# A change to a kernel

A Trainium2 kernel in Tile. Each change is traced through the code before it is run; then its result is given, and at the end why.

## The inputs

From the reference program:

~~~python
D_MODEL = 1024
BATCH = 1
SEQ = 256
DEPTH = 2
N_MIXERS = 4
GROUP_WIDTH = D_MODEL // N_MIXERS
HEADS = 4
HEAD_DIM = GROUP_WIDTH // HEADS
CONV_WIDTH = 3
SGU_CHUNK = 128
GLA_KEY_DIM = HEAD_DIM // 2
GLA_GATE_RANK = 16
GLA_GATE_NORMALIZER = 16.0
LA_CHUNK = 16
D_FF = 2816
N_EXPERTS = 8
TOP_K = 2
D_FF_EXPERT = 3584
N_MOD = 6
N_DENSE_LAYERS = (DEPTH + 1) // 2
N_MOE_LAYERS = DEPTH // 2
EPS = 1e-6
PROJ_SIZES = (
    GROUP_WIDTH, GROUP_WIDTH, GROUP_WIDTH,
    GROUP_WIDTH, GROUP_WIDTH,
    HEADS * GLA_KEY_DIM, HEADS * GLA_KEY_DIM, GROUP_WIDTH,
    GLA_GATE_RANK, GROUP_WIDTH,
    GROUP_WIDTH, GROUP_WIDTH, GROUP_WIDTH, GROUP_WIDTH,
)
IN_PROJ_WIDTH = sum(PROJ_SIZES)
N_HEADS = 16
HEAD_DIM_2 = D_MODEL // N_HEADS
HD = N_HEADS * HEAD_DIM_2
ROT_DIM = HEAD_DIM_2 // 4
ROPE_THETA = 500000.0
Q_BLOCK = 128
N_KV_GROUPS = 2
HEADS_PER_GROUP = N_HEADS // N_KV_GROUPS
CMP_LEN = 32
CMP_STRIDE = 16
CMP_HIDDEN = 256
SLC_LEN = 64
SLC_TOPK = 16
WIN = 512
def setup_inputs(seed=0):
    out = dict(first_inputs(seed))
    for name, value in second_inputs(seed + 1).items():
        if name != "x":
            out[name + "_2"] = value
    return out
def setup_inputs(seed=0):
    import zlib
    import numpy as np
    out = dict(_drawn_inputs(seed))
    spreads = {}
    factors = {'norm_ffn_g': 3.015,
     'sgu_norm_g': 8.0,
     'sgu_b': 8.0,
     'gla_b_gate': 5.515,
     'gla_norm_g': 7.513,
     'hgrn_lower_bounds': 3.35,
     'hgrn_norm_g': 8.0,
     'a_norm_2': 4.768,
     'a_b_f_2': 2.891,
     'a_q_gain_2': 8.0,
     'a_k_gain_2': 7.142,
     'kv_norm_2': 8.0,
     'kc_pe_2': 22.148,
     'vc_pe_2': 63.003,
     'kc_gain_2': 8.0,
     'ks_gain_2': 8.0,
     'kw_gain_2': 8.0,
     'b_norm_2': 8.0,
     'b_b_gate_2': 46.884,
     'b_q_gain_2': 8.0,
     'f_norm_2': 2.698,
     'f_conv_b_2': 5.654}
    for name, (base, spread) in spreads.items():
        noise = np.random.default_rng([zlib.crc32(name.encode()), seed]).standard_normal(out[name].shape)
        drawn = base * np.exp(spread * noise) if base else spread * noise
        out[name] = jnp.asarray(drawn.astype(out[name].dtype))
    for name, factor in factors.items():
        out[name] = (out[name] * factor).astype(out[name].dtype)
    return out
~~~

## The kernel

This version passes the check below. Parts that the changes do not touch are left out, as marked.

~~~python
from contextlib import ExitStack, contextmanager
import numpy as np
import concourse.bass as bass
import concourse.tile as tile
from concourse import mybir
from concourse._compat import with_exitstack
FT = mybir.dt.float32
FR = mybir.dt.float32r
BF = mybir.dt.bfloat16
I32 = mybir.dt.int32
U32 = mybir.dt.uint32
AF = mybir.ActivationFunctionType
OP = mybir.AluOpType
AX = mybir.AxisListType
P = 128
T = 256
D = 1024
NE = 8
# ... lines 19 to 32 left out
        self.at, self.parts, self.n, self.early = {}, [], 0, 0
# ... lines 34 to 38 left out
        self.at[name] = (self.n, a.shape[1])
# ... lines 40 to 42 left out
        return np.ascontiguousarray(np.concatenate(self.parts, 1).astype(np.float32, copy=False))
# ... lines 44 to 129 left out
    rows = np.concatenate([np.arange(512), 512 + _PAIRS, 768 + _PAIRS])
# ... lines 131 to 163 left out
class Stream:
# ... lines 165 to 170 left out
        self.held = 0
        self.across, self.AHEAD, self.pinned = False, -1, 0
        self.lent, self.other, self.until = [], [], 0
    def lend(self, tiles):
        self.lent += tiles
        self.load(self.held + self.RAW)
    def add(self, ap, halves=True):
# ... lines 178 to 192 left out
    def split_to(self, n, pool=False):
        n = min(n, self.SPLIT - self.pinned) - sum(self.across <= self.units[h // 2][1] for h in range(self.used, self.cut))
        while n > 0 and self.cut < 2 * len(self.units):
            u, h = divmod(self.cut, 2)
            if self.units[u][1]:
# ... lines 198 to 201 left out
                hi = self.splitp.tile([P, 1024], FR, name="hi", tag="hi")
                lo = self.splitp.tile([P, 1024], FR, name="lo", tag="lo")
# ... lines 204 to 212 left out
        for _ in range(2):
# ... lines 214 to 222 left out
        before, self.AHEAD = self.AHEAD, -1
# ... lines 224 to 243 left out
class Core:
# ... lines 245 to 253 left out
        self.part = ExitStack()
        self.mine = self.part.enter_context(tc.tile_pool(name="first", bufs=1, side="right"))
        self.psum = pool("psum", bufs=8, space=bass.MemoryType.PSUM)
# ... lines 257 to 271 left out
        ps = self.ps("warm")
        for _ in range(n):
# ... lines 274 to 282 left out
    def ps(self, name="ps"):
        self.names += 1
        return self.psum.tile([P, 512], FT, name=f"{name}{self.names}", tag="ps")
    def w(self, shape, name, dtype=FT, bufs=1):
        self.names += 1
        n = 4 * int(np.prod(shape[1:]))
        tag = next(t for t in self.classes if t >= n)
        if self.own and tag == 4096:
            return self.own.pool.tile(shape, dtype, name=f"{name}_{self.names}", tag="own", bufs=5)
        return self.work.tile(shape, dtype, name=f"{name}_{self.names}", tag=f"c{tag}", bufs=self.classes[tag])
# ... lines 293 to 299 left out
    def aside(self, shape, name, dtype, tag):
        if self.own:
            return self.w(shape, name, dtype)
        self.names += 1
        return self.nrm.tile(shape, dtype, name=f"{name}{self.names}", tag=tag, bufs=2)
    def phase(self, name, side="left", **classes):
        self.shut()
        self.open = ExitStack()
        self.classes = {int(k[1:]): n for k, n in classes.items()}
        self.work = self.open.enter_context(self.tc.tile_pool(name=name, bufs=1, reuse_waits="tile", side=side))
    def col(self, cols, sb, name, shape=None):
# ... lines 311 to 313 left out
    def cc(self, name):
        return self.col(self.kc, self.consts, name)
# ... lines 316 to 322 left out
    def split_of(self, src, shape, tag, hi_eng="v", bufs=1):
        hi = self.w(shape, tag + "h", FR, bufs)
        lo = self.w(shape, tag + "l", FR, bufs)
        self.split_into(hi, lo, src, hi_eng)
        return hi, lo
    def split_into(self, hi, lo, src, hi_eng="v"):
        if hi_eng == "v":
            self.nc.vector.tensor_copy(hi, src)
        else:
            self.nc.scalar.copy(hi, src)
        self.nc.vector.tensor_tensor(lo, src, hi.bitcast(FT), op=OP.subtract)
# ... lines 334 to 350 left out
                self.nrm.tile([P, D], FT, name=f"xn{self.names}", tag="xn", bufs=2))
    def turn_rows(self, xn, c):
        ps = self.ps("tr").rearrange("p (k t) -> p k t", k=4)
        for k in range(4):
            self.nc.tensor.transpose(ps[:, k], xn[:, (4 * c + k) * P:(4 * c + k + 1) * P], self.cc("ident"))
        return ps
    def feat(self, tt, c, ps, gain, shift):
        nc, v = self.nc, self.nc.vector
        j = 4 * c
        hi, lo = (h[:, j:j + 4, tt * P:(tt + 1) * P] for h in self.hT)
# ... lines 361 to 370 left out
        late = c == 0 and shift is not None
# ... lines 372 to 381 left out
    def feats(self, gain, shift=None, early=False):
        def rows(tt, r, xn, n):
# ... lines 384 to 386 left out
            else:
                if tt and n:
                    self.nc.vector.tensor_scalar(xn[:, s], self.x[:, tt, s], r, None, op0=OP.mult)
                else:
                    self.nc.scalar.activation(xn[:, s], self.x[:, tt, s], AF.Copy, scale=r)
        return rows, lambda tt, c, ps: self.feat(tt, c, ps, gain, shift), early
    def summed(self, tt, row, n):
        st, xn = row
        s = slice(n * 512, (n + 1) * 512)
        self.nc.scalar.activation(xn[:, s], self.x[:, tt, s], AF.Square, accum_out=st[:, n:n + 1])
        if n == 0:
            self.nc.vector.tensor_scalar(st[:, 2:3], st[:, 0:1], 1.0 / D, EPS, op0=OP.mult, op1=OP.add)
    def scaled(self, tt, row, then):
        st, xn = row
        self.rms(st[:, 3:4], st[:, 1:2], 1.0 / D, st[:, 2:3])
        for n in range(2):
            then[0](tt, st[:, 3:4], xn, n)
    def normed(self, then):
        rows = [self.rows() for _ in range(2)]
        for tt in range(2):
            for n in range(2):
                self.summed(tt, rows[tt], n)
        for tt in range(2):
            self.scaled(tt, rows[tt], then)
        yield
        ps = [[self.turn_rows(xn, c) for c in range(2)] for _, xn in rows]
        yield
        for tt in range(2):
# ... lines 415 to 418 left out
    def close(self, acc, items, gate, then, gap=None):
        rows = [self.rows() for _ in range(2)] if then else None
        m = len(items) // 2
        rest = []
        for tt in range(2):
            for n in range(2):
                for i, (g, half, first, last) in enumerate(items):
# ... lines 426 to 429 left out
                if not then:
                    t, c = slice(tt * P, (tt + 1) * P), slice(n * 512, (n + 1) * 512)
# ... lines 432 to 459 left out
    def feat_mm(self, ps, half):
        hi, lo = self.hT
        wh, wl = (t.rearrange("p (k c) -> p k c", k=8) for t in half)
        for k in range(8):
            self.mm3(ps, (wh[:, k], wl[:, k]), (hi[:, k], lo[:, k]), k == 0, k == 7)
    def tok_half(self, tt):
        hi, lo = self.hT
# ... lines 467 to 470 left out
        s = slice(tt * P, (tt + 1) * P)
        for j in range(8):
            wh, wl = self.firsts[j // 4 * 2:][:2]
            self.mm3(self.first[tt][:, :256], (hi[:, j, s], lo[:, j, s]), (wh[:, j % 4], wl[:, j % 4]), j == 0, j == 7)
# ... lines 475 to 477 left out
        ps = self.ps("fu")
# ... lines 479 to 488 left out
    def tok_halves(self):
        hi, lo = self.hT
        ps = [self.ps("tu"), self.ps("tu")]
        for h in range(2):
# ... lines 493 to 495 left out
            for tt in range(2):
                for k in range(4):
                    j, s = 4 * h + k, slice(tt * P, (tt + 1) * P)
                    self.mm3(ps[tt][:, :256], (hi[:, j, s], lo[:, j, s]), (wh[:, k], wl[:, k]), j == 0, j == 7)
        return ps
    def narrow(self, ap, n, queue=None):
        raw = self.w([P, 8, n], "nw", FT, 1)
# ... lines 503 to 505 left out
    def narrow_mm(self, wt, n):
        hi, lo = self.hT
        ps = self.ps("nr")[:n, :T]
        for k in range(8):
            self.mm3(ps, (wt[0][:, k], wt[1][:, k]), (hi[:, k], lo[:, k]), k == 0, k == 7)
        return ps
    def down_half(self, acc, g, half, first, last, tt, n):
        s, c = slice(tt * P, (tt + 1) * P), slice(n * 512, (n + 1) * 512)
        self.mm3(acc[tt][n], (g[0][:, s], g[1][:, s]), (half[0][:, c], half[1][:, c]), first, last)
    def down(self, acc, g, half, first, last):
        for tt in range(2):
            for n in range(2):
                self.down_half(acc, g, half, first, last, tt, n)
    def setup(self):
        nc, a, keep = self.nc, self.a, self.keep
        self.kc, self.kv = constants(), vectors(SHAPES)
        self.x = keep.tile([P, 2, D], FT, name="x")
        self.consts = keep.tile([P, self.kc.n], FT, name="consts")
        self.vecs = keep.tile([P, self.kv.n], FT, name="vecs")
        self.tables(nc.scalar, True)
        nc.scalar.dma_start(self.x, a["x"].rearrange("(t p) d -> p t d", p=P))
        self.hT = (keep.tile([P, 8, T], FR, name="hTh"), keep.tile([P, 8, T], FR, name="hTl"))
# ... lines 528 to 532 left out
        self.eps = keep.tile([P, 1], FT, name="eps")
        self.cT = self.mine.tile([P, 8], FT, name="cT")
# ... lines 535 to 538 left out
        self.modc = self.mine.tile([P, 2, 48], FT, name="modc")
        self.gs = self.mine.tile([P, 2, 2, 8], FT, name="gs")
        nc.gpsimd.memset(self.eps, EPS)
    def tables(self, queue, early):
        for t, cols, n in ((self.vecs, self.kv, "vecs"), (self.consts, self.kc, "consts")):
            c = slice(cols.early) if early else slice(cols.early, cols.n)
            queue.dma_start(t[:, c], self.a[n][:, c])
    def setup_late(self):
        nc = self.nc
        names = ["aqgain", "akgain", "kcgain", "ksgain", "kwgain", "bqgain"] + [n + l for n in ("glag", "hgg") for l in "01"]
        self.gains = self.keep.tile([P, len(names)], FT, name="gains")
        for i, n in enumerate(names):
            nc.gpsimd.tensor_scalar(self.gains[:, i:i + 1], self.vv(n), -0.5, None, op0=OP.mult)
        self.gain = {n: self.gains[:, i:i + 1] for i, n in enumerate(names)}
        nc.gpsimd.tensor_copy(self.identb, self.cc("ident"))
        nc.gpsimd.tensor_copy(self.negb, self.cc("causneg"))
        nc.gpsimd.tensor_copy(self.placeb, self.cc("place"))
        nc.gpsimd.tensor_copy(self.oneb, self.cc("one"))
        nc.gpsimd.memset(self.zerob, 0.0)
    def ada(self, l, g):
        nc = self.nc
        ps = self.ps("ada")
# ... lines 561 to 572 left out
        nc.scalar.copy(row, ps)
        tr = self.ps("adt")
        for b in range(4):
            nc.tensor.transpose(tr[:, b * P:(b + 1) * P], row[:, b * P:(b + 1) * P], self.cc("ident"))
# ... lines 577 to 585 left out
        if g > 0:
# ... lines 587 to 589 left out
            for h in range(2):
                gp = self.ps("gate")
                nc.tensor.matmul(gp, self.cc("ident")[:, 32 * (j0 + h):32 * (j0 + h) + 1].to_broadcast([P, P]), row,
                                 start=True, stop=True)
                c = slice(h * 512, (h + 1) * 512)
# ... lines 595 to 608 left out
    def lower_bounds(self):
        nc = self.nc
        t = self.w([P, 3, 2], "lb")
        self.lb = self.mine.tile([P, 2, 2], FT, name="lbs")
# ... lines 613 to 625 left out
    def linear(self, q, scale, masks, k, la, v, gain, gated, out):
        nc, w = self.nc, self.w
        ve, m = nc.vector, nc.tensor.matmul
        nt = k.shape[1]
# ... lines 630 to 634 left out
        for i in range(nt):
            ve.tensor_tensor_scan(b[:, i], self.cc("reset"), la[:, i], 0.0, op0=OP.mult, op1=OP.add)
# ... lines 637 to 654 left out
        ps = self.ps("lt")
        for tt in range(2):
            for i in range(nt):
                o = (tt * nt + i) * P
                nc.tensor.transpose(ps[:, o:o + P], ku[:, i, tt * P:(tt + 1) * P], self.cc("ident"))
        nc.scalar.copy(kut.rearrange("p a f -> p (a f)"), ps[:, :2 * nt * P])
        ps = [self.ps("lsc") for _ in range(hg)]
        for tt in range(2):
            s = slice(tt * P, (tt + 1) * P)
            for i in range(nt):
                o = (tt * nt + i) * P
                for h in range(hg):
                    r = slice(h * kd, (h + 1) * kd)
                    m(ps[h][:, o:o + P], kk[r, i, s], qq[r, i, s], start=True, stop=True)
        sc = [t[:, i:i + 2 * nt] for t in [w([P, 4, P], "lsc") for _ in range(2)] for i in range(0, 4, 2 * nt)]
        for h in range(hg):
            ve.tensor_tensor(sc[h], ps[h][:, :2 * nt * P].rearrange("p (a i) -> p a i", i=P),
                             self.cc("chunk")[:, None, :].to_broadcast([P, 2 * nt, P]), op=OP.mult)
        vx = w([P, 2, 2, 256], "vx")
        for i in range(2):
            ve.tensor_scalar(vx[:, i], v, self.cc("parity")[:, i:i + 1], None, op0=OP.mult)
# ... lines 676 to 681 left out
        ve.tensor_tensor(dec.rearrange("p (a n) -> p a n", a=nt), b.rearrange("p a (n j) -> p a n j", j=16)[:, :, :, 15],
                         self.cc("reset")[:, None, :16].to_broadcast([P, nt, 16]), op=OP.mult)
        ps = [self.ps("lkv") for _ in range(4)]
        st = [w([P, 64, 16], "lst") for _ in range(nt)]
        for i in range(nt):
            for tt in range(2):
                o = (i * 2 + tt) * P
                for h in range(hg):
                    hh = i * hg + h
                    for r in range(4):
                        s = slice(32 * r, 32 * r + 32)
# ... lines 693 to 695 left out
        for i in range(nt):
            for r in range(4):
# ... lines 698 to 701 left out
                else:
                    nc.scalar.copy(o, s)
            self.names += 1
            d = self.mine.tile([P, 64, 16], FT, name=f"ldec{self.names}", tag="row", bufs=3)
            nc.scalar.copy(d, dec[:, None, i * 16:(i + 1) * 16].to_broadcast([P, 64, 16]))
            ve.tensor_tensor_scan(f2(st[i]), f2(d), f2(st[i]), 0.0, op0=OP.mult, op1=OP.add)
        yield
        po = self.ps("lo").rearrange("p (a t) -> p a t", a=2)
        m(f(po).rearrange("p (a b) -> p a b", a=4), self.zerob.to_broadcast([P, P]), self.identb[:, None, :].to_broadcast([P, 4, P]),
          start=True, stop=False)
        for tt in range(2):
            s = slice(tt * P, (tt + 1) * P)
# ... lines 714 to 718 left out
        for n in range(1, 16):
            s = slice(n * 16, (n + 1) * 16)
# ... lines 721 to 726 left out
        m(ms, self.cc("mean64"), f(sq), start=True, stop=True)
# ... lines 728 to 731 left out
        self.split_into(out[0], out[1], y)
        yield
    def mixers(self, l, fill):
        nc, v = self.nc, self.nc.vector
        yh = self.w([P, 8, T], "yh", FR)
        yl = self.w([P, 8, T], "yl", FR)
# ... lines 738 to 741 left out
        def tok(ps, tag):
            t = self.w([P, 2, 256], tag)
            for tt in range(2):
                nc.scalar.copy(t[:, tt], ps[tt][:, :256])
            return t
        def whole(ps, tag):
            t = self.w([P, 2, T], tag)
            nc.scalar.copy(t, ps)
            return t
        hi = tok(self.first, "hi_")
# ... lines 752 to 764 left out
        ps = unit()
# ... lines 766 to 775 left out
        g1 = self.linear(hq, 1.0, self.cc("halves"), kf, laf, hi, self.gain[f"hgg{l}"], sg, (yh[:, 6:8], yl[:, 6:8]))
        next(g1)
        ps = self.ps("la")
# ... lines 779 to 787 left out
        v.tensor_scalar(scq, self.cc("quarter"), 32 ** -0.5, None, op0=OP.mult)
# ... lines 789 to 791 left out
        ps = self.tok_unit()
# ... lines 793 to 795 left out
        for tt in range(2):
# ... lines 797 to 799 left out
        for tt in range(2):
# ... lines 801 to 806 left out
        ps = self.ps("sgm").rearrange("p (a t) -> p a t", a=2)
# ... lines 808 to 819 left out
        self.split_into(yh[:, 2:4], yl[:, 2:4], ys)
        ps = unit()
        v.tensor_tensor(z, ps, z, op=OP.mult)
# ... lines 823 to 830 left out
        ps = unit()
        v.tensor_tensor(cv, ps, cv, op=OP.mult)
        next(g2)
        self.split_into(yh[:, 0:2], yl[:, 0:2], cv)
        return yh, yl, g1, g2
    def mixer_weights(self, l, queue):
# ... lines 837 to 839 left out
        w = self.w([P, 4, P], "sguw", FT, 1)
        queue.dma_start(w, a["sgu_w"][l])
        g = self.w([P, 256], "sgug", FT, 1)
        queue.dma_start(g, a["sgu_g"][l:l + 1, :].partition_broadcast(P).rearrange("p a d -> p (a d)"))
        b = self.w([P, 2, P], "sgub", FT, 1)
# ... lines 845 to 847 left out
        nc.vector.tensor_tensor(w, w, self.cc("upto")[:, None, :].to_broadcast([P, 4, P]), op=OP.mult)
        yield next(wag), w, g, b
    def residual(self, acc, gate, tt, n, tmp, eng=None):
        v = self.nc.vector
        s = slice(n * 512, (n + 1) * 512)
# ... lines 853 to 857 left out
    def accs(self):
        return [[self.ps("acc") for _ in range(2)] for _ in range(2)]
    def project(self, y, gate, then, order=range(8), between=lambda: None, acc=None, gap=None, close=None):
        k0 = 8 - self.TAIL
        if acc is None:
            acc = self.accs()
            for i, k in enumerate(order[:k0]):
# ... lines 865 to 870 left out
    def gated_ffn(self, pair, fill, gate, then, hT=None, gap=None):
# ... lines 872 to 874 left out
        for j in range(n):
# ... lines 876 to 879 left out
            if j == n - 1:
                g.append(pair(j, a, b))
# ... lines 882 to 885 left out
            if j < n - 1:
                g.append(pair(j, a, b))
# ... lines 888 to 891 left out
        return self.close(acc, [(*t, False, i == 3) for i, t in enumerate(items)], gate, then, gap)
# ... lines 893 to 918 left out
    def routing(self, l, n):
        nc = self.nc
        gain, shift = self.gs[:, l, n], self.modc[:, l, 24 * n:24 * n + 8]
        rows = []
        for cols, name in ((gain, "gr"), (shift, "sr")):
            rows.append(self.w([P, D], name))
            self.spread(rows[-1], cols)
        bias, weight = self.w([P, 8], "rb"), self.w([P, 8, 8], "rw")
        ps = self.ps("rb")[:, :8]
        for k in range(8):
            nc.tensor.matmul(ps, shift[:, k:k + 1].to_broadcast([P, P]), self.router[:, k], start=k == 0, stop=k == 7)
        nc.scalar.copy(bias, ps)
        nc.gpsimd.tensor_tensor(weight, self.router, gain[:, :, None].to_broadcast([P, 8, 8]), op=OP.mult)
        return rows, weight, bias
    def close_routed(self, acc, items, gate, mod, _):
# ... lines 934 to 936 left out
        rows = [self.rows() for _ in range(2)]
        hs = [[t.rearrange("p a b -> p (a b)")[:, tt * D:(tt + 1) * D] for tt in range(2)] for t in self.hT]
        junk, lg = self.ps("sq"), self.ps("lg")
        logits, idx = self.w([P, 2, 8], "logit"), self.w([P, 2, 8], "idx", U32)
        self.routes = self.keep.tile([P, 64], FT, name="routes")
        self.top, self.rank = (self.routes[:, i:i + 16].rearrange("p (t e) -> p t e", t=2) for i in (0, 16))
        self.hot = self.routes[:, 32:].rearrange("p (t i e) -> p t i e", t=2, i=2)
        self.sel = self.keep.tile([P, 2, 8], BF, name="sel")
        def turn(tt, n):
            ps = self.turn_rows(self.x[:, tt], n)
            t = self.nrm.tile([P, 4, P], FT, name=f"xt{tt}{n}", tag="tf", bufs=2)
            nc.scalar.copy(t, ps)
            yield
            for k in range(4):
                m(lg[:, 8 * tt:8 * tt + 8], t[:, k], weight[:, 4 * n + k], start=n + k == 0, stop=n + k == 4)
            yield
# ... lines 953 to 956 left out
        def split(tt, n):
            s = slice(n * 512, (n + 1) * 512)
            self.split_into(hs[0][tt][:, s], hs[1][tt][:, s], rows[tt][1][:, s], "s")
        def scaled(tt):
            st, xn = rows[tt]
            self.rms(st[:, 3:4], st[:, 1:2], 1.0 / D, st[:, 2:3])
            for n in range(2):
                s = slice(n * 512, (n + 1) * 512)
                v.scalar_tensor_tensor(xn[:, s], xn[:, s], st[:, 3:4], shift[:, s], op0=OP.mult, op1=OP.add)
        turns = [turn(tt, n) for tt in range(2) for n in range(2)]
        for tt in range(2):
            st, xn = rows[tt]
            for n in range(2):
                s = slice(n * 512, (n + 1) * 512)
                for i, (g, half, first, last) in enumerate(items):
# ... lines 972 to 979 left out
                self.residual(acc, gate, tt, n, xn, v)
# ... lines 981 to 983 left out
                nc.gpsimd.tensor_tensor(xn[:, s], self.x[:, tt, s], gain[:, s], op=OP.mult)
# ... lines 985 to 989 left out
        self.late = [self.row(None) for _ in range(2)]
        for _ in turns[2]:
            pass
        self.warm(4)
        next(turns[3])
        self.warm(4)
        next(turns[3])
        self.warm(9)
        scaled(1)
        self.s.ahead(1, True)
        top(1)
# ... lines 1001 to 1009 stand in the diff
        m(ps[:, 8:16], self.placeb, self.sel[:, 1], start=False, stop=True)
# ... lines 1011 to 1017 stand in the diff
        nc, v = self.nc, self.nc.vector
        m = nc.tensor.matmul
        top, hot = self.top, self.hot.rearrange("p t i e -> p (t i) e")
        tw = self.w([P, 2, 4], "tw")
        v.tensor_tensor(tw[:, :, 0:2], top[:, :, 0:2], top[:, :, 0:1].to_broadcast([P, 2, 2]), op=OP.subtract)
        nc.scalar.activation(tw[:, :, 0:2], tw[:, :, 0:2], AF.Exp)
        v.tensor_tensor(tw[:, :, 2:3], tw[:, :, 0:1], tw[:, :, 1:2], op=OP.add)
        v.reciprocal(tw[:, :, 3:4], tw[:, :, 2:3])
        v.tensor_tensor(tw[:, :, 0:2], tw[:, :, 0:2], tw[:, :, 3:4].to_broadcast([P, 2, 2]), op=OP.mult)
        self.comb = self.w([P, 2, 8], "comb")
        for tt in range(2):
            v.tensor_scalar(self.comb[:, tt], hot[:, 2 * tt], tw[:, tt, 0:1], None, op0=OP.mult)
            v.scalar_tensor_tensor(self.comb[:, tt], hot[:, 2 * tt + 1], tw[:, tt, 1:2], self.comb[:, tt],
                                   op0=OP.mult, op1=OP.add)
        ps = self.ps("all")
        for tt in range(2):
            m(ps[:, 0:8], self.oneb.to_broadcast([P, P]), self.sel[:, tt], start=tt == 0, stop=tt == 1)
        most = self.w([P, 1], "most")
# ... lines 1036 to 1082 stand in the diff
            wh, wl = (t.rearrange("p (k c) -> p k c", k=2) for t in half())
            for k in range(2):
                j = 2 * q + k
                self.mm3(ps, (xg[0][:, j], xg[1][:, j]), (wh[:, k], wl[:, k]), j == 0, j == 7)
        return ps
    def chunk_gate(self, a, b):
        s = self.aside([P, 512], "es", FT, "xn")
        self.nc.scalar.activation(s, a, AF.Silu)
        self.nc.vector.tensor_tensor(s, b, s, op=OP.mult)
        return s
    def chunk_turn(self, s):
        ps = self.ps("et")
        for k in range(4):
            self.nc.tensor.transpose(ps[:, k * P:(k + 1) * P], s[:, k * P:(k + 1) * P], self.cc("ident"))
        hi, lo = self.w([P, 4, P], "egh", FR), self.w([P, 4, P], "egl", FR)
        f = lambda t: t.rearrange("p k t -> p (k t)")
        self.split_into(f(hi), f(lo), ps, "s")
        return hi, lo
# ... lines 1101 to 1105 left out
    def chunk_step(self, y, g, w, n, k, first, last):
        s = slice(n * 512, (n + 1) * 512)
        self.mm3(y[n], (g[0][:, k], g[1][:, k]), (w[0][:, s], w[1][:, s]), first and k == 0, last and k == 3)
    def scatter(self, y, pt, comb):
        nc, v = self.nc, self.nc.vector
        hi, lo = self.w([P, D], "yh", FR), self.w([P, D], "yl", FR)
        def split(*halves):
            parts = [slice(n * 512, (n + 1) * 512) for n in halves]
            for n, s in zip(halves, parts):
                v.tensor_tensor(y[n], y[n], self.gate[1, 2][:, s], op=OP.mult)
            for n, s in zip(halves, parts):
                nc.scalar.copy(hi[:, s], y[n])
            for n, s in zip(halves, parts):
                v.tensor_tensor(lo[:, s], y[n], hi[:, s].bitcast(FT), op=OP.subtract)
        def move(tt, n):
            s = slice(n * 512, (n + 1) * 512)
            ps = self.ps("sc")
            for i, t in enumerate((hi, lo)):
                nc.tensor.matmul(ps, pt[:, tt * P:(tt + 1) * P], t[:, s], start=i == 0, stop=i == 1)
            x = self.x[:, tt, s]
            v.scalar_tensor_tensor(x, ps, comb[tt], x, op0=OP.mult, op1=OP.add)
# ... lines 1127 to 1137 stand in the diff
        def finish():
            nonlocal y, moves
            e, c, g, p = prev
            if c == 0:
                y = [self.ps("y"), self.ps("y")]
            self.chunk_down(y, g, half, c == 0, c == 6)
            if c == 6:
                split, move = self.scatter(y, p, comb(e))
# ... lines 1146 to 1153 stand in the diff
                if pt is None:
                    pt = self.turn_places(pl)
                    self.weights()
                if prev:
                    prev = (prev[0], prev[1], self.chunk_turn(prev[2]), prev[3])
                b = self.chunk_mm(xg, half)
# ... lines 1160 to 1180 stand in the diff
        split, move = self.scatter(y, pt, comb(NE - 1))
        for k in range(4):
            self.chunk_step(y, g, w[k], 0, k, False, True)
        split(0)
        for k in range(4):
            self.chunk_step(y, g, w[k], 1, k, False, True)
            if k == 2:
                move(0, 0)
                self.s.ahead(1, True)
# ... lines 1190 to 1197 left out
    def over(self, hs):
        assert not self.s.other
        n = self.nc.values_load(self.most[0:1, 0:1], min_val=0, max_val=T)
        self.more.close()
        self.own = self.stack("over")
        with self.tc.If(n > P):
            with self.tc.For_i(0, NE, 1) as expert:
                self.overflow(expert, hs)
        self.own.close()
        self.own = None
    def overflow(self, e, hs):
        nc = self.nc
        rc = self.w([P, 2, 2], "rc")
        for i, t in enumerate((self.rank, self.comb)):
            for tt in range(2):
                nc.vector.tensor_copy(rc[:, i, tt:tt + 1], t[:, tt, bass.ds(e, 1)])
        col = lambda i: [rc[:, i, tt:tt + 1] for tt in range(2)]
        def halves(name, c):
            for i in range(4):
                raw = self.w([P, D], "oraw")
                nc.sync.dma_start(raw, self.a[name][bass.ds(e, 1), 2 * c + i // 2, :, i % 2 * D:(i % 2 + 1) * D]
# ... lines 1219 to 1225 stand in the diff
            a = self.chunk_mm(xg, halves("moe1", c).__next__)
            b = self.chunk_mm(xg, halves("moe3", c).__next__)
            self.chunk_down(y, self.chunk_turn(self.chunk_gate(a, b)), halves("moe2", c).__next__, c == 0, c == 6)
        split, move = self.scatter(y, pt, col(1))
        split(0, 1)
        for tt in range(2):
            for n in range(2):
                move(tt, n)
# ... lines 1234 to 1237 left out
    def inv_guess(self, y, ms):
        nc = self.nc
        t = self.w(list(y.shape), "ir")
# ... lines 1241 to 1248 left out
    def mean_norm(self, ps, gain, n=2 * T):
# ... lines 1250 to 1252 left out
    def mean_norm_in_two(self, ps, gain, n=2 * T):
# ... lines 1254 to 1258 left out
    def mean_norm_steps(self, ps, gain, n=2 * T):
# ... lines 1260 to 1262 left out
        nc.scalar.copy(o, ps[:, :n])
# ... lines 1264 to 1266 left out
        nc.tensor.matmul(ms[:, :n], self.cc("mean64"), sq, start=True, stop=True)
# ... lines 1268 to 1271 left out
        for i, g in enumerate(gains):
            c = slice(i * n // len(gains), (i + 1) * n // len(gains))
            nc.vector.scalar_tensor_tensor(o[:, c], o[:, c], g, sq[:, c], op0=OP.mult, op1=OP.mult)
        yield o
    def combined(self, fg, ag):
        nc, v = self.nc, self.nc.vector
        rows, junk = [], []
        then = self.feats(None, early=True)
        def half(tt, n, eng):
            s = slice(n * 512, (n + 1) * 512)
            eng.tensor_tensor(rows[tt][1][:, s], self.x[:, tt, s], fg[:, s], op=OP.mult)
        def square(tt, n, x):
            st, xn = rows[tt]
            s = slice(n * 512, (n + 1) * 512)
            nc.scalar.activation(junk[0], self.x[:, tt, s] if x else xn[:, s], AF.Square,
                                 accum_out=st[:, n:n + 1] if x else st[:, 2 + n:3 + n])
        def first(tt, n, eng):
            if not rows:
                rows.extend(self.rows() for _ in range(2))
                junk.append(self.ps("sq"))
# ... lines 1292 to 1294 left out
        def norm(tt):
            st, xn = rows[tt]
            self.names += 1
            e = self.nrm.tile([P, 4], FT, name=f"st{self.names}", tag="st", bufs=4)
# ... lines 1299 to 1303 left out
            for n in range(2):
                s = slice(n * 512, (n + 1) * 512)
                v.scalar_tensor_tensor(xn[:, s], xn[:, s], e[:, 2:3], ag[:, s], op0=OP.mult, op1=OP.mult)
        def second():
# ... lines 1308 to 1311 left out
            for _ in norm(0):
# ... lines 1313 to 1316 left out
            late = norm(1)
            next(late)
            rest = self.turned(0, rows[0][1], then)
            rest[0]()
            next(late, None)
# ... lines 1322 to 1331 left out
    def forgetting(self, last, next_norm):
# ... lines 1333 to 1337 left out
        def v_unit(u):
# ... lines 1339 to 1341 left out
            for tt in range(2):
                nc.scalar.copy(vt[:, tt, u * 256:(u + 1) * 256], ps[tt][:, :256])
# ... lines 1344 to 1363 left out
        hot = self.w([P, 16], "hot", FR)
        v.tensor_copy(hot, self.cc("hot"))
        cneg = self.w([P, T], "cneg", FR)
        lf, x, tmp = (self.w([48, T], n) for n in ("lf", "lfx", "lft"))
        nc.gpsimd.memset(cneg.bitcast(FT), 0.0)
# ... lines 1369 to 1373 left out
        v.tensor_tensor_scan(x, self.cc("one")[:48].to_broadcast([48, T]), lf, 0.0, op0=OP.mult, op1=OP.add)
        v.tensor_scalar(cneg[:48], x, -8.0, None, op0=OP.mult)
        v.scalar_tensor_tensor(cneg[32:48], x[32:48], -8.0, cneg[32:48].bitcast(FT), op0=OP.mult, op1=OP.subtract)
# ... lines 1377 to 1386 left out
        def scores(t):
            ps = [self.ps("s") for _ in range(2)]
            c = (t % 2) * T
            for q0, o, n in ((0, 0, P), (P, P, T)):
                for hh in range(2):
                    r = slice(hh * 64, (hh + 1) * 64)
# ... lines 1393 to 1399 left out
        parts = [(hh, tt, 2 * hh + tt, slice(tt * P, (1 + 2 * tt) * P)) for hh in range(2) for tt in range(2)]
        def expo(t):
            ps = st[t]
            nm = self.w([P, 3, 4], "nm")
            pr = [self.w([P, 3 * P], "p") for _ in range(2)]
# ... lines 1405 to 1417 left out
        def turn(t):
            pt = []
            for hh in range(2):
                ps = self.ps("pt")
                for b in range(3):
                    nc.tensor.transpose(ps[:, b * P:(b + 1) * P], st[t][0][hh][:, b * P:(b + 1) * P], self.cc("ident"))
                o = self.w([P, 3 * P], "pT")
                nc.scalar.copy(o, ps[:, :3 * P]) if hh else v.tensor_copy(o, ps[:, :3 * P])
                pt.append(o)
            st[t] = pt
        def values(t):
            pt = st.pop(t)
            ps = self.ps("o")
            vh = lambda tt, hh: vt[:, tt, (2 * t + hh) * 64:(2 * t + hh + 1) * 64]
            for o, b, tt, f, l in ((0, 0, 0, True, True), (P, 1, 0, True, False), (P, 2, 1, False, True)):
                for hh in range(2):
                    m(ps[hh * 64:(hh + 1) * 64, o:o + P], vh(tt, hh), pt[hh][:, b * P:(b + 1) * P], start=f, stop=l)
            self.split_into(oh[:, t], ol[:, t], ps[:, :T], "s")
# ... lines 1436 to 1442 left out
        oh, ol = self.w([P, 8, T], "oh", FR), self.w([P, 8, T], "ol", FR)
# ... lines 1444 to 1449 left out
        for t, unit in enumerate((keys(2), queries(2), keys(3), queries(3), v_unit(2), v_unit(3), downs(0, 1), downs(2),
# ... lines 1451 to 1462 left out
            if 0 <= t - 1 < 8:
                turn(t - 1)
# ... lines 1465 to 1469 left out
    def angles(self):
# ... lines 1471 to 1477 left out
        g.tensor_scalar(ang, ang, self.cc("inv"), None, op0=OP.mult)
        self.cos = self.mine.tile([P, T], FT, name="cos")
        self.sin = self.mine.tile([P, T], FT, name="sin")
        magic = 12582912.0
        for o, quarter in ((self.sin, 0.0), (self.cos, 0.25)):
# ... lines 1483 to 1485 left out
            for i, c in enumerate((6.28125, 1.93500518798828125e-3, 3.0199159819567528e-7)):
# ... lines 1487 to 1494 left out
    def rope(self, q, cos, sin, n, reps):
        nc, v = self.nc, self.nc.vector
        ps = self.ps("rp")
        nc.tensor.matmul(ps[:, :reps * n], self.cc("rot"), q, start=True, stop=True)
# ... lines 1499 to 1504 left out
    def compress(self, raw):
# ... lines 1506 to 1514 left out
        blk = [self.w([P, 16, 2, 16], "blk") for _ in range(2)]
        for i, n in enumerate(("kc", "vc")):
            pe = self.vv(n + "pe")
            nc.gpsimd.memset(blk[i][:, :, :, 15:16], 0.0)
            for g in range(2):
                for par in range(2):
                    r = slice(par * 64, (par + 1) * 64)
# ... lines 1522 to 1527 left out
        ps = self.ps("cmp")
# ... lines 1529 to 1538 left out
        nc.scalar.copy(x, ps[:64, :256])
# ... lines 1540 to 1547 left out
        ps = self.ps("cmt")
        for h in range(2):
            nc.tensor.transpose(ps[:, h * 64:(h + 1) * 64], x[:, h * P:(h + 1) * P], self.cc("ident")[:64, :64])
        v.tensor_copy(hid.rearrange("p h i n -> p (h i n)"), ps[:, :P])
        yield
        ps = self.ps("kc")
# ... lines 1554 to 1561 left out
        ps = self.ps("vc")
# ... lines 1563 to 1566 left out
        for s in range(4):
            r = slice(32 * s, 32 * s + 15)
# ... lines 1569 to 1577 left out
    def sparse(self, rows, brow, hT, next_norm):
# ... lines 1579 to 1584 left out
        for tt in range(2):
            nc.scalar.copy(vt[:, tt].rearrange("p b g d -> p (b g d)"), self.first[tt][:, :256])
        ps = self.feat_unit()
        raw = self.w([P, 2, T], "raw")
        nc.scalar.copy(raw.rearrange("p a t -> p (a t)"), ps)
        then = self.feats(brow)
        for tt in range(2):
            st, xn = rows[tt]
            for n in range(2):
                then[0](tt, st[:, 3:4], xn, n)
# ... lines 1595 to 1616 left out
        for tt in range(2):
# ... lines 1618 to 1623 left out
        gt = self.w([P, 2, 48], "gt")
        qT, st, cm, ops = {}, {}, {}, {}
        vis = self.cc("cmpvis").rearrange("p (a n) -> p a n", a=2)
        neg = self.cc("cmpneg").rearrange("p (a n) -> p a n", a=2)
        def gates():
            ps = self.ps("gt")
            for tt in range(2):
                nc.tensor.transpose(ps[:, tt * 48:(tt + 1) * 48], e[:, tt * P:(tt + 1) * P], self.cc("ident")[:48, :48])
            v.tensor_scalar(gt, ps[:, :96].rearrange("p (a n) -> p a n", a=2), 1.0, None, op0=OP.add)
            v.reciprocal(gt, gt)
        gates4 = gt.rearrange("p a (b g t) -> p a b g t", b=3, g=2)
        def compressed(u):
            ps = [self.ps("c") for _ in range(2)]
            for tt in range(2):
                for ti in range(2):
                    for g in range(2):
                        r = slice(g * 64, (g + 1) * 64)
# ... lines 1641 to 1666 left out
        def compressed_turn(u):
            ps = self.ps("ct")
            e = cm[u][0]
            for tt in range(2):
                nc.tensor.transpose(ps[:, tt * P:(tt + 1) * P], e[:, tt].rearrange("p s n -> p (s n)"), self.cc("ident"))
            o = self.w([P, T], "pct")
            nc.scalar.copy(o, ps[:, :T])
            cm[u] = o
        def scores(t, tt):
            u, ti = divmod(t, 2)
            n = (1 + tt) * P
            pss = [self.ps("s")[:, :2 * n].rearrange("p (b k) -> p b k", b=2) for _ in range(2)]
            for g in range(2):
                r = slice(g * 64, (g + 1) * 64)
# ... lines 1681 to 1696 left out
        def turn(t, tt):
            pr, nm = st[t, tt]
            n = (1 + tt) * P
            pr = pr.rearrange("p g b k -> p (g b k)")
            o = self.w([P, 4 * n], "pT")
            for h in range(1 + tt):
                ps = self.ps("pt")
                for b in range(4):
                    nc.tensor.transpose(ps[:, b * P:(b + 1) * P], pr[:, (4 * h + b) * P:(4 * h + b + 1) * P], self.cc("ident"))
                c = slice(h * 512, (h + 1) * 512)
                v.tensor_copy(o[:, c], ps) if h else nc.scalar.copy(o[:, c], ps)
            v.reciprocal(nm[:, 2], nm[:, 2])
            v.tensor_tensor(nm[:, 3].rearrange("p g b -> p b g"), nm[:, 2].rearrange("p g b -> p b g"),
                            gates4[:, tt, 1:3, :, t], op=OP.mult)
            st[t, tt] = o, nm
        def values(t, tt):
            pt, nm = st[t, tt]
            ps = self.ps("o")[:, :256].rearrange("p (b g d) -> p b g d", b=2, g=2)
            for b in range(2):
                for g in range(2):
                    for kt in range(1 + tt):
                        j = (2 * g + b) * (1 + tt) + kt
                        m(ps[:, b, g], pt[:, j * P:(j + 1) * P], vt[:, kt, b, g], start=kt == 0, stop=kt == tt)
# ... lines 1720 to 1725 left out
        def fold(t, tt):
            u, ti = divmod(t, 2)
# ... lines 1728 to 1731 left out
            m(ps, st.pop((t, tt)), self.cc("ident"), start=False, stop=True)
            if tt:
                self.split_into(oh[:, t], ol[:, t], ops.pop(t)[:, :T], "s")
        q = [turning(self.gain["bqgain"]) for _ in range(4)]
# ... lines 1736 to 1761 left out
        more = [[] for _ in range(20)]
        for i, u in ((0, 1), (1, 1), (2, 1), *((2 + j, 2) for j in range(5)), *((6 + j, 3) for j in range(5))):
            more[i].append((query, u))
        for i in range(3):
            more[i].append((keys,))
        acc, outs = [], []
        def downs(tt, k):
            if k == 0:
                acc.append([self.ps("acc") for _ in range(2)])
# ... lines 1771 to 1776 left out
        for i, tt, k in ((11, 0, 0), (11, 0, 1), (12, 0, 2), (13, 0, 3), (15, 1, 0), (15, 1, 1), (16, 1, 2), (17, 1, 3)):
            more[i].append((downs, tt, k))
        for i, u in ((3, 0), (4, 1), (7, 2), (11, 3)):
            for j, f in enumerate((compressed, compressed_shares, compressed_turn)):
                more[i + j].append((f, u))
        seq = [(t, tt) for t in range(8) for tt in range(2)]
        for i in range(len(seq) + 3):
# ... lines 1784 to 1787 left out
            if 0 <= i - 1 < 16:
                turn(*seq[i - 1])
            if 0 <= i - 2 < 16:
                values(*seq[i - 2])
            for f, *u in more[i]:
# ... lines 1793 to 1797 left out
    def conv_ffn(self, l, then, hT=None):
        def angles():
            g = self.angles()
            next(g)
            for _ in range(12):
# ... lines 1803 to 1806 left out
    def plan(self):
# ... lines 1808 to 1815 left out
        def ffn(up0, up1, dn, n):
            nonlocal units
            for j in range(11):
                units.append((up0(j), True))
                some(n[2 * j])
                units.append((up1(j), True))
                some(n[2 * j + 1])
                if j > 1:
                    units.append((dn(j - 2), True))
            units += [(dn(9), True), (dn(10), True)]
        for l in range(2):
            for i, n in zip((9, 10, 0, 1, 2, 4, 3, 11, 8, 5, 6, 7), self.FILL[4 * l]):
                if l and i == 9:
                    some(*self.FILL[3])
                units.append((a["w_in"][l, i], True))
# ... lines 1831 to 1886 left out
        many = (n for part in self.FILL for n in part)
# ... lines 1888 to 1931 left out
        rows = self.conv_ffn(0, self.feats(self.row(a["kvg"]), early=True), kT)
# ... lines 1933 to 1945 left out
def body(ctx, tc, a, out, stop=None):
# ... lines 1947 to 1960 left out
~~~

## The check

Each version is built for the chip and then run in the instruction-level simulator with its race detector on. The run must end, and the outputs must be finite and agree with the reference within bounds. A version can fail by a data race, a semaphore race, a deadlock, NaN or inf, wrong values, a read of memory that it has not written, or a refusal by the build. The simulator fills memory that was never written with NaN and refuses most reads of bytes that still belong to an earlier tile. Tile gives a tile its slot at its first write; tiles of one tag take their slots in the order in which the code first writes them, while other ready work may be reordered; a deadlock over slots is found when the kernel is built. The race detector takes semaphore waits and drains, with what follows from them, as order. Queue order serves between TensorE's matmuls and transposes, except in the row-tile case below; on another engine it does not order a compute instruction's write after an earlier compute instruction's read, whatever the distance. It also counts as data races, when nothing orders them, two engines on one PSUM bank and 32-partition quadrant, reads included; two matmuls from different row tiles of one tiling mode into one bank and quadrant; and two Pool instructions in which different Q7 cores both read or both write the same 16 partitions, the cores being counted from each operand's start partition. A wait on an engine's compute instruction covers its earlier compute instructions. Most reads of SBUF or PSUM bytes last written under another tensor's name are refused, padding included.

## Change 1, to the kernel above

~~~diff
--- before.py
+++ after.py
@@ -1001,9 +1001,9 @@
         v.tensor_tensor(self.hot, self.cc("iota")[:, None, None, :8].to_broadcast([P, 2, 2, 8]),
                         idx[:, :, 0:2, None].to_broadcast([P, 2, 2, 8]), op=OP.is_equal)
         v.tensor_tensor(self.sel, self.hot[:, :, 0], self.hot[:, :, 1], op=OP.add)
-        self.phase("moe", "right", c64=10, c256=1, c1024=3, c2048=4, c4096=4)
+        self.phase("moe", "right", c64=10, c256=1, c1024=2, c2048=5, c4096=6)
         self.more = self.stack("more")
-        self.s.lend([[self.more.pool.tile([P, 2048], FT, name=f"more{i}")] for i in range(5)] + [self.late])
+        self.s.lend([[self.more.pool.tile([P, 2048], FT, name=f"more{i}")] for i in range(4)] + [self.late])
         ps = self.ps("rank")
         m(ps[:, 0:8], self.placeb, self.sel[:, 0], start=True, stop=True)
         m(ps[:, 8:16], self.oneb.to_broadcast([P, P]), self.sel[:, 0], start=True, stop=False)
@@ -1011,7 +1011,7 @@
         self.warm(4)
         split(1, 0)
         v.tensor_copy(self.rank, ps[:, :16].rearrange("p (a e) -> p a e", a=2))
-        pl = self.places([self.rank[:, tt, 0:1] for tt in range(2)])
+        pl = self.places(self.ranks(0) + self.ranks(1))
         split(1, 1)
         return hs, pl
     def weights(self):
@@ -1036,47 +1036,36 @@
         self.most = self.w([P, 1], "mosti", I32)
         v.tensor_reduce(most, ps[:, 0:8], axis=AX.X, op=OP.max)
         v.tensor_copy(self.most, most)
+    def ranks(self, e):
+        return [self.rank[:, tt, e:e + 1] for tt in range(2)]
     def places(self, rank, base=0.0):
-        pl = self.w([P, 2, P], "pl", FR)
-        for tt in range(2):
-            self.nc.vector.tensor_scalar(pl[:, tt], self.cc("iota"), base - 1024, rank[tt], op0=OP.add, op1=OP.is_equal)
+        n = len(rank) // 2
+        pl = self.w([P, 2, n, P], "pl", FR)
+        for i, r in enumerate(rank):
+            self.nc.vector.tensor_scalar(pl[:, i % 2, i // 2], self.cc("iota"), base - 1024, r, op0=OP.add, op1=OP.is_equal)
         return pl
-    def turn_places(self, pl):
+    def turn_places(self, pl, i=0):
         pt = self.aside([P, T], "pt", FR, "tf")
         ps = self.ps("plt")
         for tt in range(2):
-            self.nc.tensor.transpose(ps[:, tt * P:(tt + 1) * P], pl[:, tt].bitcast(FT), self.cc("ident"))
+            self.nc.tensor.transpose(ps[:, tt * P:(tt + 1) * P], pl[:, tt, i].bitcast(FT), self.cc("ident"))
         self.nc.scalar.copy(pt, ps[:, :T])
         return pt
-    def gather(self, pl, h, steps=True):
+    def gather(self, pl, h):
         nc = self.nc
-        out = (self.w([P, 8, P], "xh", FR), self.w([P, 8, P], "xl", FR))
-        rows = []
-        def collect(c):
-            s = slice(c * 512, (c + 1) * 512)
-            ps = self.ps("ga")
-            for i in range(4):
-                tt, part = divmod(i, 2)
-                nc.tensor.matmul(ps, pl[:, tt], h[part][tt][:, s], start=i == 0, stop=i == 3)
-            rows.append(self.aside([P, 512], "gr", FT, "xn"))
-            nc.scalar.copy(rows[c], ps)
-        def turn(c):
-            ps = self.ps("gt")
-            for k in range(4):
-                nc.tensor.transpose(ps[:, k * P:(k + 1) * P], rows[c][:, k * P:(k + 1) * P], self.cc("ident"))
-            hi, lo = (o[:, 4 * c:4 * c + 4].rearrange("p k t -> p (k t)") for o in out)
-            self.split_into(hi, lo, ps, "s")
-        collect(0)
-        if steps:
-            yield
-            turn(0)
-        collect(1)
-        if steps:
-            yield
-        else:
-            turn(0)
-        turn(1)
-        yield out
+        n = pl.shape[2]
+        out = [(self.w([P, 8, P], "xh", FR), self.w([P, 8, P], "xl", FR)) for _ in range(n)]
+        for c in range(0, 8, 4 // n):
+            ps = self.ps("ga").rearrange("p (k e t) -> p k e t", e=n, t=P)
+            for k in range(4 // n):
+                f = slice((c + k) * P, (c + k + 1) * P)
+                for i in range(4):
+                    tt, part = divmod(i, 2)
+                    nc.tensor.matmul(ps[:, k], h[part][tt][:, f], pl[:, tt], start=i == 0, stop=i == 3)
+            for e, (hi, lo) in enumerate(out):
+                s = slice(c, c + 4 // n)
+                self.split_into(hi[:, s], lo[:, s], ps[:, :, e], "s")
+            yield out
     def chunk_mm(self, xg, half):
         ps = self.ps("h")
         for q in range(4):
@@ -1127,11 +1116,10 @@
         return split, move
     def experts(self, hs, pl, late, done):
         nc = self.nc
-        rank = lambda e: [self.rank[:, tt, e:e + 1] for tt in range(2)]
         comb = lambda e: [self.comb[:, tt, e:e + 1] for tt in range(2)]
         half = self.s.half
         self.s.ahead(2)
-        xg, = self.gather(pl, hs, False)
+        *_, xgs = self.gather(pl, hs)
         pt = None
         prev = y = nxt = None
         moves = []
@@ -1146,8 +1134,11 @@
                 split(0, 1)
                 moves = [(move, tt, n) for tt in range(2) for n in range(2)]
         for e in range(NE):
+            xg = xgs[e % 2]
             for c in range(7):
                 a = self.chunk_mm(xg, half)
+                if e == NE - 1 and c == 1:
+                    self.over(hs)
                 for move, *m in moves:
                     move(*m)
                 moves = []
@@ -1160,21 +1151,22 @@
                 s = self.chunk_gate(a, b)
                 if prev:
                     finish()
-                if e < NE - 1:
+                if e < NE - 1 and e % 2:
+                    if c == 2:
+                        npl = self.places(self.ranks(e + 1) + self.ranks(e + 2))
                     if c == 3:
-                        npl = self.places(rank(e + 1))
-                    if c == 4:
-                        npt = self.turn_places(npl)
                         nxt = self.gather(npl, hs)
-                    if c > 3:
+                    if c > 2:
                         ready = next(nxt)
+                if e < NE - 1 and c == 4:
+                    npt = self.turn_places(npl if e % 2 else pl, 1 - e % 2)
                 prev = (e, c, s, pt)
-                if e == NE - 1 and c == 0:
-                    self.over(hs)
                 if e == NE - 1 and c == 4:
                     late()
             if e < NE - 1:
-                xg, pt = ready, npt
+                pt = npt
+                if e % 2:
+                    xgs, pl = ready, npl
         g = self.chunk_turn(prev[2])
         self.exp_ln()
         w = self.s.halves(4)
@@ -1219,7 +1211,7 @@
                                   .rearrange("o p f -> (o p) f"))
                 yield self.split_of(raw, [P, D], "os", "s")
         pl = self.places(col(0), float(P))
-        *_, xg = self.gather(pl, hs)
+        *_, (xg,) = self.gather(pl, hs)
         pt = self.turn_places(pl)
         y = [self.ps("y"), self.ps("y")]
         for c in range(7):
~~~

### Trace

1. The hunks in order.
- `phase("moe")`: c1024 3→2, c2048 4→5, c4096 4→6 slots; lent `more` tiles 5→4.
- `places` is called for experts 0 and 1 together; `pl` becomes [P,2,n,P] FR.
- `turn_places` gains an index `i`.
- `gather` is rewritten: `h` is the stationary operand, `pl[:, tt]` the moving one, output goes straight to "xh"/"xl" pairs; tags "ps", c4096.
- `experts`: one gather per pair of experts; `over` moves from the end of (7,0) to (7,1), after `a = self.chunk_mm`.
- `overflow` unpacks a single pair.

2. SBUF space. The work pool grows by −1024 + 2048 + 2×4096 = +9216 bytes per partition. `more` shrinks by one [P,2048] FT tile, 8192 bytes. While both are open the net is +1024 bytes. After `self.more.close()`, `own` takes 5×4096 = 20480 bytes beside the larger work pool, where `more` held 32768. That moment needs 12288 bytes less than the peak, provided both stack in the same place. The full total cannot be formed, since `Core` and `Stream` pools are left out.

3. `places`. With four ranks n = 2, and i = 0..3 writes `pl[:,0,0]`, `pl[:,1,0]`, `pl[:,0,1]`, `pl[:,1,1]`. The ranks arrive as (e,tt0), (e,tt1), (e+1,tt0), (e+1,tt1), so index [tt, expert] is right and every byte is written. Size 4×2×2×128 = 2048 selects c2048. In `overflow` n = 1 gives 1024 bytes, c1024.

4. `gather` with n = 2. c runs 0, 2, 4, 6: four yields. `ps` is [k=2, e=2, t=128] = 512 columns. The matmul gives out[feature, (e, slot)] = Σ_token h[token, feature]·pl[token, (e, slot)], with K = 128, M = 128, N = 256; both operands are FR in SBUF. Over tt and part this sums hi+lo of the selected token, feature-major, which is what `chunk_mm` takes as `xg[0][:, j]`. Two groups share the bank: k=0 ends its four matmuls before k=1 starts. The Trainium skill, "PSUM — Partial Sum Buffer", states that a starting matmul clears bits and not data, so k=0's finished sum survives. `ps[:, :, e]` is [P,2,128], matching `hi[:, s]`. With n = 1: c = 0, 4, `ps[:, k]` 128 columns, `s` four wide. All eight blocks are written either way.

5. Generator count. For odd e < 7, `nxt` is made at c=3 and `next` runs at c = 3, 4, 5, 6: four calls for four yields. The last call writes blocks 6 and 7 before `xgs, pl = ready, npl`. At e=5 the ranks are 6 and 7, in range. e=7 uses `xgs[1]` from that gather.

6. `turn_places` index. For even e, `pl` index 1 is expert e+1. For odd e, `npl` index 0 is expert e+1. At e=0 the first `pt` is `turn_places(pl)` with i=0. At e=6, c=4, `pl` is the (6,7) tile and index 1 is expert 7. Tag "tf" is allocated once per expert at c=4, as before, so its two slots rotate unchanged.

7. c4096, six slots. Users: xh, xl and the scatter's yh, yl. The opening gather takes four. At (1,0) `finish` writes yh, yl: six live. Those are released by the moves at (1,1); pair 0 was released after (0,6). At (1,3) only pair 1 is live, so four new tiles fit: six. At (2,0) the scatter of expert 1 needs two, and pair 1's last read is `b` of (1,6), earlier in program order. The pattern repeats at e = 3, 5. At (7,0): pair 7 plus yh, yl, four live. No slot waits on a later instruction.

8. c2048, five slots. egh, egl (2048 bytes each) take two per chunk, and `pl` now joins. `pl` of (0,1) lives to (0,4); `npl` from (1,2) lives to (2,4). One places tile plus two generations of eg pairs is five, the former four plus one. Inside `overflow`, "es" also falls in c2048 through `aside`. At (7,1) `pl` is dead since (6,4), and `prev[2]` is an `nrm` tile, so the class is empty on entry; the body needs es, egh, egl, three at most.

9. c1024, two slots. In the main loop `pl` has left this class. In `overflow`, `pl` (1024) and `pt` ([P,256] FR, 1024 through `aside`) are the only tiles of this class: at most two. `weights` allocates only 64-byte-class tiles.

10. The move of `over` and PSUM. Live at the new point: `a` of (7,1), one bank. `y` of expert 6 was consumed by `split(0, 1)` at (7,0); `y` of expert 7 is allocated later, in `finish` at (7,1). The body needs y (2), a, b, then "et": five, which with the outer bank is six of eight. The outer `a` is written before the block and read by `chunk_gate` after it. The passing version holds yh, yl and `s` across the same block, but only SBUF tiles; a PSUM tile of tag "ps" held across a loop that allocates "ps" is new. The slot is not released until its reader `Silu` after the block, so the pool cannot hand it to the body.

11. Order of `self.x` updates. The moves of expert 6 still follow `over`, as they did when `over` closed (7,0). Both paths add into `self.x` on VectorE through tracked tiles, and addition order is the same. `prev[2]`, yh, yl and the "tf" tile are untouched by the body, since `own` is set and diverts `aside` and the 4096 class. `self.own` is None again before `chunk_turn`.

12. `assert not self.s.other` and `self.more.close()`. One fewer lent tile and a later call point both bear on this. The call now comes four `half()` calls later, which gives the stream longer to give up lent tiles; the pairing with `lend` of four fits that. The lines of `Stream` that decide when `other` empties are left out. Closing `more` later cannot cut off a reader that the earlier close allowed.

13. The "own" tag, five slots. The body's xh, xl take two for the whole expert; `oraw`, osh, osl take three: five, as before. The removed "gr" rows only reduce c2048 use. The removed transposes leave no access without its wait, because Tile derives the waits from the accesses in the new code. ScalarE copy and VectorE subtract both read the "ga" bank, but the subtract reads `hi` and so waits on the copy; between e=0's subtract and e=1's copy the same-bank tracking of the "ps" tile serializes them.

14. Weighing. Indices, yields and slot counts close in every class. Open points are the +1024 bytes against an unknown total and the unseen stream state at the assert, both build refusals that no printed line shows. The riskiest new access is the read of `a` after the conditional block, closed by its allocation through `self.ps("h")`, which holds the bank until `chunk_gate(a, b)`. The version is expected to pass.

Verdict before the run: it passes the check (chance of passing: 72 in 100).

### Result

The version deadlocked.

~~~text
DeadlockException: Deadlock detected!
Tile ga773_12992 (needed by I-12969, BassTileConditionalBlock from kernel.py::1195) is waiting for a slot of tag 'ps' of pool 'psum' (bufs=8); only 1 of that tag's slots is held (by h768_12906), but this control-flow block can't start until as many are free as its body uses.
If the tiles on a line above must be live at the same time, raise bufs= for their tag or give some of them another tag.
  line 1949, in kernel: with tile.TileContext(nc) as tc:
~~~

## Trying a fix

The message names `ga773`, the body's first `ps` tile, as waiting although only one slot, that of `h768`, is held. The block starts only when as many slots are free as its body uses. One pass of `overflow` writes far more than eight `ps` tiles through `gather`, `chunk_mm`, `chunk_turn` and `scatter`, so it claims all eight. `h768` is `a` of chunk (7,1), filled before `self.over(hs)` and read by `chunk_gate(a, b)` only after it. Each waits for the other. The moved call set this off; step 10 counted simultaneous tiles, six of eight, instead of the block's whole claim. The repair tried here empties that bank before the block. Copying `a` to SBUF keeps the new call point, where `assert not self.s.other` has already held. Tag "xn" of `nrm` is not used inside the body.

~~~diff
--- before.py
+++ after.py
@@ -1139,4 +1139,7 @@
                 a = self.chunk_mm(xg, half)
                 if e == NE - 1 and c == 1:
+                    kept = self.aside([P, 512], "ea", FT, "xn")
+                    nc.scalar.copy(kept, a)
+                    a = kept
                     self.over(hs)
                 for move, *m in moves:
~~~

The copy is the last read of `h768`, so all eight `ps` slots can be free at the block. Tag "xn" has two slots: `s` of (7,0) and the copy. The next `s` follows `chunk_turn(prev[2])`, which frees the first. The body's c2048 and c1024 claims meet no live tile, and yh, yl stay in c4096. Values are unchanged. A second fault behind the deadlock, in space or in the unseen stream lines, remains possible. Chance of passing: 79 in 100.

The patched version passed the check.

The run confirms that with `a` copied out before `self.over(hs)` the block can be ordered, and the check found no second fault; the patched version was not run on a chip. The patch cures the fault and keeps the moved call. It gives up one ScalarE copy, ordered before the block, and an "xn" slot held across it. By the printed lines the end of (7,0), where no "ps" tile is live, is another place free of this deadlock; whether `assert not self.s.other` holds there with four lent tiles rests on lines that are left out.

## Why change 1 failed

The deciding rule comes from the message: a control-flow block whose body uses no tile of that tag from outside can't start until as many slots of the tag are free as its body uses for the tiles it allocates, at most all of that tag's slots. By the printed lines (`chunk_down` is left out) the body makes 30 "ps" allocations: 2 "ga", 1 "plt", 2 "y", 7×3 for a, b and "et", and 4 "sc". Before the change the call closed (7,0), where `chunk_gate` had read a and b and `split(0, 1)` had read `y`, so no "ps" tile had a reader after the block.

On a chip. The build stops while the instructions are being ordered, so no program exists and nothing reaches a chip.

The trace in hindsight. Step 10 went wrong. It named the new condition, "a PSUM tile of tag "ps" held across a loop that allocates "ps" is new", and closed it with "the pool cannot hand it to the body". That assumes a block takes slots as straight-line code does. Step 14 repeated this: it treated `a` holding its bank as the protection, when that hold is the fault.

The printed code showed the warning. `w` gives 4096-byte tiles a separate "own" tag inside the block, while yh and yl are held across it, and the passing kernel called `over` where no "ps" tile is live. Steps 8 and 9 used the same count of concurrent tiles, and did no harm because c2048 and c1024 were empty on entry. The two open points of step 14, space and the assert, did not stop the patched version. Step 7 also miscounted without harm: its "six live" at (1,0) is four, because expert 0's xh and xl were last read at (0,6), which leaves those of expert 1 with yh and yl.

To carry over. When a change moves a `tc.If` or loop block, list the tiles written before it and read after it for every tag the body allocates. If the body uses no tile of that tag from outside, compare the free slots with what the whole body uses of that tag, at most all of its slots, not with the number of tiles live at one time.
